# A change to a kernel

A Trainium2 kernel in raw Bass. Each change is traced through the code before it is run; then its result is given, and at the end why.

## The inputs

From the reference program:

~~~python
D_MODEL = 1024
BATCH = 1
SEQ = 128
DEPTH = 2
DEC_BATCH = 1
DEC_SEQ = 256
PAST_LEN = 128
GRID_W = 64
HEAD_DIM = 64
A_HEADS = 6
A_WIDTH = A_HEADS * HEAD_DIM
LORA_W = 64
LORA_A = 64
LORA_G = 128
N_DIR = 2
DECAY_SCALE = 0.606531
B_Q_HEADS = 6
B_KV_HEADS = 2
B_WIDTH = B_Q_HEADS * HEAD_DIM
KV_WIDTH = B_KV_HEADS * HEAD_DIM
ROPE_THETA = 10000.0
Q_BLOCK = 128
POOL_WINDOWS = (2, 4, 8, 16)
C_GROUPS = 4
C_GROUP_W = 64
C_WIDTH = C_GROUPS * C_GROUP_W
MIX_WIDTH = A_WIDTH + B_WIDTH + C_WIDTH
IN_SPLITS = (A_WIDTH, A_WIDTH, A_WIDTH, N_DIR * LORA_W, N_DIR * LORA_A, LORA_G,
             B_WIDTH, KV_WIDTH, KV_WIDTH, C_WIDTH)
IN_COLS = sum(IN_SPLITS)
N_GROUPS = 4
EXP_PER_GROUP = 4
N_EXPERTS = N_GROUPS * EXP_PER_GROUP
TOP_K_INNER = 2
D_EXPERT = 256
ALPHA = (2 * DEPTH) ** 0.25
BETA = (8 * DEPTH) ** -0.25
LN_EPS = 1e-5
GN_EPS = 64e-5
QK_EPS = 1e-6
kernel_name = "hybrid_rwkv7_gqa_pool_hmoe_diffusion_step"
F32 = jnp.float32
~~~

The reference program's inputs, by name, type and shape:

~~~text
x_prompt: float32 [1, 128, 1024]
x_sample: float32 [1, 256, 1024]
state_rwkv: float32 [1, 2, 2, 6, 64, 64]
cache_k: float32 [1, 2, 128, 2, 64]
cache_v: float32 [1, 2, 128, 2, 64]
c: float32 [1, 1024]
c_ctx: float32 [1024]
w_in: float32 [2, 1024, 2432]
w_out: float32 [2, 1024, 1024]
w_mod: float32 [2, 1024, 6144]
b_mod: float32 [2, 6144]
ln1_g: float32 [2, 1024]
ln1_b: float32 [2, 1024]
ln2_g: float32 [2, 1024]
ln2_b: float32 [2, 1024]
rw_w0: float32 [2, 2, 384]
rw_w2: float32 [2, 2, 64, 384]
rw_a0: float32 [2, 2, 384]
rw_a2: float32 [2, 2, 64, 384]
rw_g2: float32 [2, 128, 384]
rw_kk: float32 [2, 384]
rw_ka: float32 [2, 384]
rw_rk: float32 [2, 6, 64]
rw_gn_g: float32 [2, 384]
rw_gn_b: float32 [2, 384]
q_norm: float32 [2, 64]
k_norm: float32 [2, 64]
pool_w: float32 [2, 4, 64, 64]
pool_scale: float32 [2, 256]
rt_grp_w: float32 [2, 1024, 4]
rt_grp_b: float32 [2, 4]
rt_exp_w: float32 [2, 1024, 16]
rt_exp_b: float32 [2, 16]
moe_w1: float32 [2, 16, 1024, 256]
moe_w3: float32 [2, 16, 1024, 256]
moe_w2: float32 [2, 16, 256, 1024]
~~~

## The kernel

This version passes the check below. Parts that the changes do not touch are left out, as marked.

~~~python
from contextlib import ExitStack
import numpy as np
import concourse.bass as bass
from concourse import mybir
ALU = mybir.AluOpType
ACT = mybir.ActivationFunctionType
AX = mybir.AxisListType
F32 = mybir.dt.float32
U8 = mybir.dt.uint8
P = 128
DEPTH = 2
D = 1024
KT = D // P
SEQ, DEC = 128, 256
T = SEQ + DEC
NT = T // P
GRID_W = 64
HD = 64
AH = 6
NJ = AH // 2
# ... lines 21 to 26 left out
ALPHA = (2 * DEPTH) ** 0.25
# ... lines 28 to 34 left out
SLOT = 4096
IN_COLS = ((1536, 512), (2048, 384), (768, 384), (1152, 384), (0, 384), (384, 384))
OUT_TILES = (3, 3, 2)
N_MOD = 12
# ... lines 39 to 47 stand in the diff
PLACE = {item: n for n, item in enumerate(ORDER)}
N_PAR_DMAS = 19
CTILE = 32
FRONT = 19 + 12 + 4 + NJ + NJ
# ... lines 52 to 55 left out
def landed_value(n):
    return sum(16 * item_dmas(ORDER[m]) for m in range(n % RING, n + 1, RING))
def constants():
    f = np.float32
    ident = np.eye(P, dtype=f)
    ones_d = np.full((P, P), 1.0 / D, f)
    head_ones = np.kron(np.eye(2), np.ones((HD, HD))).astype(f)
# ... lines 63 to 77 left out
    def band(length):
        out = np.zeros((4, length, length), f)
        tt = np.arange(length)
        for g, w in enumerate(POOL_WINDOWS):
            lo, hi = np.clip(tt - w // 2, 0, length), np.clip(tt + w // 2, 0, length)
# ... lines 83 to 88 left out
    s, tt = np.arange(P)[:, None], np.arange(P)[None, :]
# ... lines 90 to 103 left out
def build(nc, a, out):
    y_prompt, y_sample, new_state, new_k, new_v = out
    with ExitStack() as ctx:
        def sb(name, shape, dt=F32):
            return ctx.enter_context(nc.sbuf_tensor(name, shape, dt))
        def sem(name):
            return ctx.enter_context(nc.semaphore(name))
        bank = [ctx.enter_context(nc.psum_tensor(f"bank{i}", [P, 512], F32)) for i in range(8)]
        n_mats = a["mats"].shape[1]
        cst = sb("cst", [P, n_mats])
# ... lines 114 to 117 left out
        ident, ones_d, head_ones, rot = const(P), const(P), const(P), const(P)
        rope_cos, rope_sin = const(DEC), const(DEC)
# ... lines 120 to 123 left out
        lev = sb("lev", [P, LEVELS, 3, P], U8)
        ones_row = sb("ones_row", [1, P])
        eps = sb("eps", [P, 3])
        h = sb("h", [P, KT, T])
        u = sb("u", [P, KT, T])
        mixed = u
        ring = sb("ring", [P, RING, SLOT])
        par = sb("par", [P, DEPTH, NPAR])
# ... lines 132 to 137 stand in the diff
        lora_a2 = sb("lora_a2", [P, NJ * P])
        lora_g2 = sb("lora_g2", [P, NJ * P])
        pool_w = sb("pool_w", [P, 2, HD])
        route_w = sb("route_w", [P, KT, 20])
        route_b = sb("route_b", [1, 20])
# ... lines 143 to 149 stand in the diff
            n = int(np.prod(shape))
            v = region[:, off[0]:off[0] + n]
            off[0] += n
            assert off[0] <= REGION, off[0]
            if len(shape) == 2:
                v = v.rearrange("p (a b) -> p a b", a=shape[0])
            if len(shape) == 3:
                v = v.rearrange("p (a b c) -> p a b c", a=shape[0], b=shape[1])
            return v
        r_t = view(NJ, T)
# ... lines 160 to 164 left out
        lo_g = view(T)
        v_tok = view(NT, NJ * P)
# ... lines 167 to 174 left out
        scaled = view(4, NJ, 2 * P)
        tok_m = view(2, NJ, 2 * P)
        lmasks = view(3, 4, P)
# ... lines 178 to 184 stand in the diff
        off[0] = shared
        k_t = view(NJ, T)
        lo_w = view(T)
        lo_a = view(T)
        qk = view(4, T)
# ... lines 190 to 192 left out
        vp = view(NT, T)
        ckt = view(P)
        kh_out = view(P)
        stat = view(3, 18)
        pool_d = view(2, T)
        bands = view(4 * SEQ + 8 * DEC)
# ... lines 199 to 201 left out
        prob = qk_s[:, 0:2, :]
# ... lines 203 to 240 left out
        khead_mm, rot_mm, ckt_mm = sem("khead_mm"), sem("rot_mm"), sem("ckt_mm")
# ... lines 242 to 247 left out
        modt_mm = sem("modt_mm")
# ... lines 249 to 252 left out
        head_cp, cond_up, front_cp = sem("head_cp"), sem("cond_up"), sem("front_cp")
        kh_cp, ckt_cp, prob_up, pt_cp, o_cp = sem("kh_cp"), sem("ckt_cp"), sem("prob_up"), sem("pt_cp"), sem("o_cp")
# ... lines 255 to 258 left out
        modr_cp, modt_cp = sem("modr_cp"), sem("modt_cp")
# ... lines 260 to 263 left out
        set_up, mod_up, u_up = sem("set_up"), sem("mod_up"), sem("u_up")
        qk_sq, kk_sq, qk_up, qkr_up, max_up, pn_up = (sem("qk_sq"), sem("kk_sq"), sem("qk_up"), sem("qkr_up"),
                                                      sem("max_up"), sem("pn_up"))
        rot_up = sem("rot_up")
# ... lines 268 to 276 left out
        def tc(t):
            return slice(t * P, (t + 1) * P)
        def both(m):
# ... lines 280 to 285 stand in the diff
            return bank[b][:, :].rearrange("p (q n) -> p q n", q=4)
        XL = 2 * NJ * (LEVELS - 2) + NJ
        def xi(l, s, k, j, which):
            base = (l * 3 + s) * XL
            if k < LEVELS - 1:
                return base + (k - 1) * 2 * NJ + 2 * j + which + 1
            return base + (LEVELS - 2) * 2 * NJ + j + 1
        def used(n):
            kind, l, i = ORDER[n]
            if kind == "mod":
                return mod_mm, N_MOD * l + i + 1
# ... lines 297 to 303 left out
        def skip(eng, jn, per_job):
            for s, per in per_job:
                eng.wait_ge(s, per * jn)
                eng.sem_inc(s, per)
        block = ctx.enter_context(nc.Block())
        @block.sync
        def _(sp):
            def item(n, first_expert=None):
# ... lines 312 to 317 left out
                def halves(dst, src):
                    k = dst.shape[1] // 2
                    sp.dma_start(dst[:, 0:k], src[:, 0:k]).then_inc(landed, 16)
                    sp.dma_start(dst[:, k:2 * k], src[:, k:2 * k]).then_inc(landed, 16)
# ... lines 322 to 324 left out
                elif kind == "in" and i == 0:
                    lo, n_cols = IN_COLS[0]
                    dst = w.rearrange("p (c n) -> p c n", c=KT)
                    src = a["w_in"][l].rearrange("(c p) n -> p c n", p=P)[:, :, lo:lo + n_cols]
                    for hq in range(GRP * KVH):
                        to = P * (hq % GRP) + HD * (hq // GRP)
                        sp.dma_start(dst[:, :, to:to + HD], src[:, :, hq * HD:(hq + 1) * HD]).then_inc(landed, 16)
                    sp.dma_start(dst[:, :, T:n_cols], src[:, :, T:n_cols]).then_inc(landed, 16)
                elif kind == "in":
                    lo, n_cols = IN_COLS[i]
                    halves(w[:, 0:KT * n_cols].rearrange("p (c n) -> p c n", c=KT),
                           a["w_in"][l].rearrange("(c p) n -> p c n", p=P)[:, :, lo:lo + n_cols])
                elif kind == "out":
                    lo = P * sum(OUT_TILES[:i])
                    n_cols = P * OUT_TILES[i]
                    dst = w[:, 0:KT * n_cols].rearrange("p (c n) -> p c n", c=KT)
                    src = a["w_out"][l][:, lo:lo + n_cols]
                    sp.dma_start(dst[:, 0:NJ], src[0:NJ * P].rearrange("(c p) n -> p c n", p=P)).then_inc(landed, 16)
                    for g in range(KVH):
                        lo_r = NJ * P + g * GRP * HD
                        sp.dma_start(dst[g * HD:(g + 1) * HD, NJ:2 * NJ],
                                     src[lo_r:lo_r + GRP * HD].rearrange("(c p) n -> p c n", p=HD)).then_inc(landed, 16)
                    sp.dma_start(dst[:, 2 * NJ:KT],
                                 src[2 * NJ * P:D].rearrange("(c p) n -> p c n", p=P)).then_inc(landed, 16)
# ... lines 349 to 366 left out
            while n < len(ORDER):
# ... lines 368 to 380 left out
                with sp.Else():
                    for m in range(JOB_ITEMS):
                        slot = slot_in[(n + m) % RING]
                        sp.wait_ge(slot, landed_value(n + m - RING))
                        sp.sem_inc(slot, landed_value(n + m) - landed_value(n + m - RING))
                n += JOB_ITEMS
        @block.gpsimd
        def _(pool):
            pool.dma_start(level, a["level"]).then_inc(level_in, 16)
            for l in range(DEPTH):
# ... lines 391 to 407 left out
                for d in range(2):
                    for e in range(2):
                        src = a["state_rwkv"][0, l, d].rearrange("(j e) v k -> e v j k", e=2)[e]
                        pool.dma_start(state_nat[e * HD:(e + 1) * HD, :, d, e * HD:(e + 1) * HD], src).then_inc(small_in, 16)
                pool.wait_ge(u_up, 2 * KT * l + KT)
                pool.dma_start(bands, a["bands"]).then_inc(bands_in, 16)
                pool.wait_ge(front_cp, FRONT * l + 5)
                pool.dma_start(new_v[0, l].rearrange("t h c -> t (h c)"), vp[:, 0, 0:P]).then_inc(v_out, 16)
                pool.wait_ge(kh_cp, l + 1)
                pool.dma_start(new_k[0, l].rearrange("t h c -> t (h c)"), kh_out).then_inc(k_out, 16)
                for s in range(3):
# ... lines 419 to 426 left out
                    for m in (x_m, xt_m):
                        for j in range(NJ):
                            if s > 0 and m is xt_m:
                                pool.wait_ge(sa_mm, NJ * (n - 1) + j + 1)
                            pool.tensor_copy(m[:, j], ident.unsqueeze(1).broadcast_to([P, 4, P])).then_inc(x_init, 1)
                pool.wait_ge(so_cp, 2 * (l + 1))
                for d in range(2):
                    for e in range(2):
                        dst = new_state[0, l, d].rearrange("(j e) v k -> e v j k", e=2)[e]
                        pool.dma_start(dst, state_out[e * HD:(e + 1) * HD, :, d, e * HD:(e + 1) * HD]).then_inc(s_out, 16)
# ... lines 437 to 445 left out
        def _(pe):
# ... lines 447 to 450 left out
            def attention(l):
                def unit(i):
                    return i // AH, i % AH
                def scores(i):
# ... lines 455 to 469 stand in the diff
                    n = 18 * l + i
                    pe.wait_ge(pn_up, n + 1)
                    if i >= 2:
                        pe.wait_ge(pt_cp, n - 1)
                    for c in range(1 if t == 0 else 3):
                        last = pe.transpose(bank[2 + i % 2][:, tc(c)], prob[:, i % 2, tc(c)], ident)
                    last.then_inc(pt_mm, 1)
                def outs(i):
# ... lines 478 to 481 left out
                    dst = bank[4 + t][g * HD:(g + 1) * HD, tc(j)]
                    if t == 0:
                        values = [vp[:, 0, g * HD:(g + 1) * HD]]
                    else:
                        values = [vp[:, 1, g * HD:(g + 1) * HD], vp[:, 2, g * HD:(g + 1) * HD],
                                  ctx_v[:, g * HD:(g + 1) * HD]]
                    for c, vals in enumerate(values):
# ... lines 489 to 498 stand in the diff
                        outs(i - 2)
            def pooling(l):
                pe.wait_ge(o_cp, 3 * l + 3)
                pe.wait_ge(bands_in, 16 * (l + 1))
                for c in range(2):
                    for g in range(2):
                        dst = bank[6 + c][g * HD:(g + 1) * HD, :]
                        src = slice(P + (2 * c + g) * HD, P + (2 * c + g + 1) * HD)
                        pe.matmul(dst[:, 0:P], vp[:, 0, src], band_p[:, 2 * c + g, :], start=True, stop=True)
                        for k in range(2):
                            last = pe.matmul(dst[:, P:T], vp[:, 1 + k, src], band_s[:, 2 * (2 * c + g) + k, :],
                                             start=(k == 0), stop=(k == 1))
                    last.then_inc(pool_mm, 1)
                for c in range(2):
                    pe.wait_ge(pool_cp, 2 * l + c + 1)
                    for g in range(2):
                        rows_g = slice(g * HD, (g + 1) * HD)
# ... lines 516 to 518 left out
            def rwkv_step(l, s):
# ... lines 520 to 581 left out
                if l + 1 < DEPTH:
                    pe.wait_ge(modt_cp, N_MOD * (l + 1) + 4 * (s + 1))
# ... lines 584 to 621 left out
                def outputs(j):
# ... lines 623 to 627 left out
                    for d in range(2):
# ... lines 629 to 631 left out
                        for e in range(2):
# ... lines 633 to 635 left out
                            pe.matmul(bank[b][rows_e, tc(d)], v_tok[:, t, j * P + e * HD:j * P + (e + 1) * HD],
                                      masks_of[j][:, 2, 2 * d + e, :], start=False, stop=True, skip_group_check=True)
                        dst = bank[b][:, tc(2 + d)]
                        pe.matmul(dst, tok_m[:, 1, j, tc(d)], v_tok[:, t, tc(j)], start=True, stop=False,
# ... lines 640 to 653 left out
                if s == 0:
                    pe.wait_ge(state_up, NJ * n + NJ)
                    for d2 in range(2):
                        for q in range(3):
# ... lines 658 to 679 stand in the diff
                    pe.wait_ge(ready, per(c))
                    last = pe.matmul(bank[4 + which][:, 0:T], ones_d, src[:, c, :], start=(c == 0), stop=(c == KT - 1))
                last.then_inc(ln_mm, 1)
            pe.wait_ge(cst_in, 16)
            pe.wait_ge(par_in, 16 * N_PAR_DMAS)
            for l in range(DEPTH):
                pe.transpose(bank[l][:, 0:n_par(l)], rows[0:n_par(l), l, :],
                             ident[0:n_par(l), 0:n_par(l)]).then_inc(head_mm, 1)
            pe.wait_ge(x_in_s, 16 * NT)
            for t in range(NT):
                for half in range(2):
                    for q in range(4):
                        last = pe.transpose(bank[2 + 2 * t + half][:, tc(q)], x_in[:, t, tc(4 * half + q)], ident)
                    last.then_inc(head_mm, 1)
            for l in range(DEPTH):
# ... lines 695 to 702 stand in the diff
                n_front = [0]
# ... lines 704 to 709 stand in the diff
                    return bank[b]
                for c in range(KT):
                    pe.wait_ge(u_up, 2 * KT * l + c + 1)
                for i in range(len(IN_COLS)):
# ... lines 714 to 719 stand in the diff
                                last_c = pe.matmul(dst[:, 0:n_cols], u[:, c, tc(m)], w[:, c, :],
                                                   start=(c == 0), stop=(c == KT - 1))
                            else:
# ... lines 723 to 728 stand in the diff
                            dst = front_bank()
                            pe.matmul(dst[:, 0:T], head_ones, qk_s[:, m, :], start=True, stop=True).then_inc(front_mm, 1)
                        pe.wait_ge(small_in, 16 * SMALL * (l + 1))
                        pe.transpose(bank[7][:, 0:P], ctx_k[:, :], ident).then_inc(ckt_mm, 1)
                    if i == 3:
                        pe.wait_ge(qk_up, l + 1)
                        pe.wait_ge(ckt_cp, l + 1)
                        pe.transpose(bank[7][:, 0:P], qk[:, 3, 0:P], ident).then_inc(khead_mm, 1)
                    if i >= 4:
                        if i == 4:
                            pe.wait_ge(kh_cp, l + 1)
                        else:
                            pe.wait_ge(rot_up, 2 * l + 1)
                        for m in range(2):
                            last_c = pe.matmul(bank[7][:, m * DEC:(m + 1) * DEC], rot, qk[:, 2 * (i - 4) + m, P:T],
# ... lines 744 to 750 stand in the diff
                            pe.matmul(dst[:, 0:T], w2[d * HD:(d + 1) * HD, tc(j)], lo[d * HD:(d + 1) * HD, :],
                                      start=True, stop=True).then_inc(front_mm, 1)
                pe.wait_ge(kk_sq, l + 1)
# ... lines 754 to 756 left out
                for j in range(NJ):
                    dst = front_bank()
                    for t in range(NT):
                        last = pe.transpose(dst[:, tc(t)], v_tok[:, t, tc(j)], ident)
                    last.then_inc(front_mm, 1)
                pe.wait_ge(front_cp, FRONT * (l + 1))
# ... lines 763 to 773 left out
                for j in range(NJ):
                    pe.matmul(bank[3 + j][:, 0:T], lora_g2[:, tc(j)], lo_g, start=True, stop=True).then_inc(g_mm, 1)
# ... lines 776 to 910 left out
        def _(act):
            def copy(dst, src):
                return act.activation(dst, src, ACT.Copy)
            def row(at_row, n, src, cols=P, to=0, layers=DEPTH):
                act.dma_start(rows[at_row:at_row + n, 0:layers, to:to + cols],
                              src.rearrange("l (a b) -> a l b", b=cols)).then_inc(par_in, 16)
            act.dma_start(cst[:, :], a["mats"]).then_inc(cst_in, 16)
            for s, name in enumerate(("c_ctx", "c")):
                src = a[name].rearrange("(k p) -> k p", p=P) if s == 0 else a[name][0].rearrange("(k p) -> k p", p=P)
                act.dma_start(rows[COND + KT * s:COND + KT * (s + 1), 0, :], src).then_inc(par_in, 16)
# ... lines 921 to 931 left out
            for at_row, name in ((QN, "q_norm"), (KN, "k_norm")):
                for e in range(2):
                    row(at_row, 1, a[name], HD, e * HD)
            for t in range(NT):
                src = a["x_prompt"][0] if t == 0 else a["x_sample"][0, (t - 1) * P:t * P]
                act.dma_start(x_in[:, t, :], src).then_inc(x_in_s, 16)
            for l in range(DEPTH):
                act.wait_ge(head_mm, l + 1)
                copy(par[:, l, 0:n_par(l)], bank[l][:, 0:n_par(l)]).then_inc(head_cp, 1)
            act.wait_ge(head_cp, 1)
            for k in range(KT):
                both_conds = par[:, 0, COND:COND + 2 * KT].rearrange("p (s k) -> p k s", s=2)[:, k, :].unsqueeze(1).broadcast_to([P, CTILE // 2, 2])
                last = act.activation(cond[:, k, :].rearrange("p (r s) -> p r s", s=2), both_conds, ACT.Silu)
            last.then_inc(cond_up, 1)
            for g in range(2 * NT):
                t, half = g // 2, g % 2
# ... lines 948 to 994 stand in the diff
                            n += 1
                for j in range(NJ):
                    act.activation(y_t[:, j, :], arrived(n), ACT.Sqrt).then_inc(front_cp, 1)
                    n += 1
                for j in range(NJ):
                    copy(v_t[:, j, :], arrived(n)).then_inc(front_cp, 1)
                    n += 1
            def attention(l):
                def width(i):
                    return P if i < AH else T
                def exps(i):
                    n = 18 * l + i
# ... lines 1007 to 1013 stand in the diff
                    n = 18 * l + i
                    act.wait_ge(pt_mm, n + 1)
                    if i >= 2:
                        act.wait_ge(o_mm, n - 1)
                    copy(prob_t[:, i % 2, 0:width(i)], bank[2 + i % 2][:, 0:width(i)]).then_inc(pt_cp, 1)
                def heads(t):
                    act.wait_ge(o_mm, 18 * l + AH * (t + 1))
                    copy(mixed[:, NJ:2 * NJ, tc(t)],
# ... lines 1022 to 1037 left out
            def rwkv_step(l, s):
# ... lines 1039 to 1056 left out
                for k in range(1, LEVELS):
# ... lines 1058 to 1062 left out
                    for j in range(NJ):
                        act.wait_ge(t_mm, (n * (LEVELS - 1) + k - 1) * NJ + j + 1)
                        copy(t_m[:, j], bank4(j)).then_inc(t_cp, 1)
# ... lines 1066 to 1068 left out
                for j in range(NJ):
                    act.wait_ge(rhs_mm, NJ * n + j + 1)
                    copy(r_s, bank[6][:, 0:2 * P]).then_inc(rhs_cp, 1)
                    act.wait_ge(sa_mm, NJ * n + j + 1)
                    copy(sa_s, bank[7][:, 0:2 * P]).then_inc(sa_cp, 1)
# ... lines 1074 to 1089 left out
            for l in range(DEPTH):
                front(l)
                attention(l)
                for c in range(2):
                    act.wait_ge(pool_mm, 2 * l + c + 1)
                    copy(pool_d[:, c, :], bank[6 + c][:, 0:T]).then_inc(pool_cp, 1)
                for c in range(2):
                    act.wait_ge(poolw_mm, 2 * l + c + 1)
                    act.activation(mixed[:, 2 * NJ + c, :], bank[6 + c][:, 0:T], ACT.Copy,
                                   scale=par[:, l, PSC + c:PSC + c + 1]).then_inc(poolw_cp, 1)
                act.wait_ge(rates_up, 2 * NJ * (l + 1))
                act.activation(edge, centre, ACT.Exp, scale=-DECAY).then_inc(edge_up, 1)
# ... lines 1102 to 1109 left out
                for j in range(NJ):
                    act.wait_ge(gn_mm, 2 * NJ * l + NJ + j + 1)
                    act.activation(gn_r[:, j, :], bank[j][:, 0:T], ACT.Sqrt, bias=eps[:, 1:2],
                                   scale=1.0 / HD).then_inc(gn_rt, 1)
                norm(l, 0)
                for g in range(2 * NT):
                    t, half = g // 2, g % 2
                    act.wait_ge(utok_mm, 2 * NT * l + g + 1)
                    copy(u_tok[:, t, 512 * half:512 * half + 512], bank[g][:, :]).then_inc(utok_cp, 1)
                act.wait_ge(d_up, 2 * l + 1)
                act.activation(g4[1], g4[0], ACT.Exp).then_inc(gexp_up, 1)
                act.wait_ge(d_up, 2 * l + 2)
                act.activation(g1[1], g1[0], ACT.Exp).then_inc(e2_up, 1)
                def prepared(job):
                    jn, b = JOBS * l + job, job % 2
                    for half in range(2):
                        act.wait_ge(xg_mm, 2 * jn + half + 1)
                        copy(xs[:, b, 4 * half:4 * half + 4, :], bank4(2 + half)).then_inc(xg_cp, 1)
                    act.wait_ge(misc_mm, jn + 1)
                    copy(sel_t[:, b, :], bank[7][:, 0:T])
                    copy(gates[:, b, :], bank[7][:, T:T + EPG]).then_inc(misc_cp, 1)
# ... lines 1131 to 1136 left out
                def turned(job, j):
                    act.wait_ge(ht_mm, EPG * (JOBS * l + job) + j + 1)
                    copy(hid[:, job % 2, 2 * j:2 * j + 2, :], bank4(4)[:, 0:2, :]).then_inc(ht_cp, 1)
                def down(job):
                    jn = JOBS * l + job
                    act.wait_ge(down_mm, 2 * jn + 2)
                    for half in range(2):
                        copy(ys[:, 512 * half:512 * half + 512], bank[5 + half][:, :]).then_inc(ys_cp, 1)
# ... lines 1145 to 1167 left out
            for g in range(2 * NT):
                t, half = g // 2, g % 2
                act.wait_ge(tail_mm, g + 1)
                copy(y_out[:, t, 512 * half:512 * half + 512], bank[g][:, :]).then_inc(tail_cp, 1)
        @block.vector
        def _(dve):
            steps = [0]
            def mark(ins):
                steps[0] += 1
                ins.then_inc(vec_step, 1)
                return steps[0]
            def after(n=None):
                dve.wait_ge(vec_step, steps[0] if n is None else n)
            def link(ins):
                mark(ins)
                after()
            tt, ts, stt = dve.tensor_tensor, dve.tensor_scalar, dve.scalar_tensor_tensor
            dve.memset(eps[:, 0:1], QK_EPS)
            dve.memset(eps[:, 1:2], GN_EPS)
            dve.memset(eps[:, 2:3], LN_EPS / ALPHA ** 2)
            dve.memset(ones_row[:, :], 1.0)
# ... lines 1189 to 1194 stand in the diff
                    for g, (lo, hi) in enumerate(STREAMS):
                        last = ts(u[:, c, lo:hi], h[:, c, lo:hi], mod[:, base + 8 + c, g:g + 1],
                                  mod[:, base + c, g:g + 1], ALU.mult, ALU.add)
                    last.then_inc(u_up, 1)
            def residual(l, c, base, psum, done):
                for g, (lo, hi) in enumerate(STREAMS):
                    last = stt(h[:, c, lo:hi], psum[:, lo:hi], mod[:, base + c, g:g + 1], h[:, c, lo:hi],
                               ALU.mult, ALU.add)
                last.then_inc(done, 1)
            def norm(l, which):
                n = 2 * l + which
                g0, b0 = ((LN1G, LN1B), (LN2G, LN2B))[which]
# ... lines 1207 to 1213 left out
                for c in range(KT):
                    mark(stt(h[:, c, :], h[:, c, :], par[:, l, g0 + c:g0 + c + 1], rstd, ALU.mult, ALU.mult))
                for c in range(KT):
                    after(first_step + c + 1)
                    ts(h[:, c, :], h[:, c, :], par[:, l, b0 + c:b0 + c + 1], None, ALU.add).then_inc(h_up, 1)
                dve.wait_ge(h_up, KT * (n + 1))
            def front(l):
                base = FRONT * l
                dve.wait_ge(front_cp, base + 4)
                tt(qk_s, qk, qk, ALU.mult).then_inc(qk_sq, 1)
                dve.memset(run[:, :, 0:1], 0.0)
                dve.wait_ge(front_cp, base + 14)
# ... lines 1226 to 1232 left out
                for m in range(2):
                    dve.wait_ge(rot_mm, 2 * l + m + 1)
                    tt(qk_s[:, 2 * m:2 * m + 2, P:T], bank[7][:, :].rearrange("p (m n) -> p m n", m=2),
                       rope_sin.unsqueeze(1).broadcast_to([P, 2, DEC]), ALU.mult).then_inc(rot_up, 1)
                dve.wait_ge(rot_up, 2 * (l + 1))
                tt(qk[:, :, P:T], rs[:, :, P:T], qk_s[:, :, P:T], ALU.add).then_inc(qkr_up, 1)
                dve.wait_ge(front_cp, base + 23)
# ... lines 1240 to 1243 left out
            def decays(l, d, j):
                dve.wait_ge(front_cp, FRONT * l + 35)
                lo = 9 * d + 3 * j
                for t in range(NT):
                    src = rate[:, d, j, tc(t)]
                    last = dve.tensor_tensor_scan(run[:, lo + t, 1:P + 1], src, src, 0.0, ALU.add, ALU.max)
                mark(last)
                mark(ts(kd_t[:, d, j, :], b_t[:, d, j, :], par[:, l, KAP + j:KAP + j + 1],
                        one_less_ka[:, j:j + 1], ALU.mult, ALU.add))
                after(steps[0] - 1)
                link(ts(centre[:, lo:lo + NT], run[:, lo:lo + NT, P], 0.5, None, ALU.mult))
                tt(run[:, lo:lo + NT, :], run[:, lo:lo + NT, :],
                   centre[:, lo:lo + NT].unsqueeze(2).broadcast_to([P, NT, P + 1]), ALU.subtract).then_inc(rates_up, 1)
                mark(tt(kd_t[:, d, j, :], kd_t[:, d, j, :], k_t[:, j, :], ALU.mult))
            def removal(l, j):
                dve.wait_ge(front_cp, FRONT * l + 38)
                mark(tt(kr[:, j, :], kd_t[:, 0, j, :], kd_t[:, 1, j, :], ALU.add))
                link(ts(y_t[:, j, :], y_t[:, j, :], 1e-12, None, ALU.max))
                link(dve.reciprocal(y_t[:, j, :], y_t[:, j, :]))
                link(tt(kk_t[:, j, :], kk_t[:, j, :], y_t[:, j, :], ALU.mult))
                for d in range(2):
                    mark(tt(b_t[:, d, j, :], b_t[:, d, j, :], kk_t[:, j, :], ALU.mult))
                stt(kr[:, j, :], r_t[:, j, :], par[:, l, RKP + j:RKP + j + 1], kr[:, j, :],
                    ALU.mult, ALU.mult).then_inc(bonus_in, 1)
            def attention(l):
# ... lines 1269 to 1275 stand in the diff
                    dve.wait_ge(prob_up, 18 * l + i + 1)
                    link(dve.reciprocal(stat[:, 2, i:i + 1], stat[:, 1, i:i + 1]))
                    ts(prob[:, i % 2, 0:w], prob[:, i % 2, 0:w], stat[:, 2, i:i + 1], None, ALU.mult).then_inc(pn_up, 1)
# ... lines 1279 to 1287 left out
            def scaled_first(l, s):
                n = l * 3 + s
                dve.wait_ge(exp_up, 6 * n + 4)
                for d in range(2):
                    t = tiles(s)[d]
                    mark(tt(scaled[:, 3, :, tc(d)], scaled[:, 2, :, tc(d)], kd_t[:, d, :, tc(t)], ALU.mult))
# ... lines 1294 to 1365 left out
            def heads_norm(l):
                for j in range(NJ):
                    dve.wait_ge(gn_mm, 2 * NJ * l + j + 1)
                    stt(y_t[:, j, :], bank[j][:, 0:T], -1.0 / HD, y_t[:, j, :], ALU.mult, ALU.add).then_inc(gn_c, 1)
# ... lines 1370 to 1380 left out
            def route(l):
                gd, ge, gm, ls, oh1, oh2, gtmp = g4[:7]
                (p1e, e2, mx, s_g, m1, m2, mw, den, p1, p2, rank, rank1, more, at_over, code, is_over, base_t) = g1
                nb, upto, base, here, ids, plan_f = row4
# ... lines 1385 to 1463 left out
            def experts(l):
# ... lines 1465 to 1473 left out
                def add(job):
# ... lines 1475 to 1480 left out
                for job in range(NG):
                    for j in range(EPG):
                        hidden(job, j)
                        if j == 0 and job > 0:
                            add(job - 1)
                    if job + 2 < NG:
                        choose(l, job + 2)
                add(NG - 1)
                dve.wait_ge(plan_up, l + 1)
                count = dve.value_load(plan[0:1, 0:1], min_val=0, max_val=2)
                for over in range(2):
                    job = OVER + over
                    with dve.If(count > over):
                        choose(l, job)
                        for j in range(EPG):
                            hidden(job, j)
                        add(job)
# ... lines 1498 to 1517 stand in the diff
                    tt(v_t[:, j, :], v_t[:, j, :], bank[j][:, 0:T], ALU.mult).then_inc(bonus_up, 1)
                dve.wait_ge(poolw_cp, 2 * (l + 1))
                dve.wait_ge(v_out, 16 * (l + 1))
# ... lines 1521 to 1536 left out
OUTPUTS = ((1, SEQ, D), (1, DEC, D), (1, DEPTH, 2, AH, HD, HD), (1, DEPTH, SEQ, KVH, HD), (1, DEPTH, SEQ, KVH, HD))
# ... lines 1538 to 1549 left out
~~~

## The check

Each version is built for the chip and then run in the instruction-level simulator with its race detector on. The run must end, and the outputs must be finite and agree with the reference within bounds. A version can fail by a data race, a semaphore race, a deadlock, NaN or inf, wrong values, a read of memory that it has not written, or a refusal by the build. The simulator fills memory that was never written with NaN and refuses most reads of bytes that still belong to an earlier tile.

## Change 1, to the kernel above

~~~diff
--- before.py
+++ after.py
@@ -39,9 +39,12 @@
 JOBS = NG + 2
 OVER = NG
 JOB_ITEMS = EPG + 2
-ORDER = [("mod", 0, i) for i in range(N_MOD)]
+MOD_FIRST = 4
+ORDER = [("mod", 0, i) for i in range(MOD_FIRST)]
 for _l in range(DEPTH):
-    ORDER += [("in", _l, i) for i in range(len(IN_COLS))]
+    for _i in range(len(IN_COLS)):
+        ORDER += [("in", _l, _i)] + ([("mod", 0, MOD_FIRST + _i)] if _l == 0 else [])
+    ORDER += [("mod", 0, i) for i in range(MOD_FIRST + len(IN_COLS), N_MOD)] if _l == 0 else []
     ORDER += [("mod", _l + 1, i) for i in range(N_MOD)] if _l + 1 < DEPTH else []
     ORDER += [("out", _l, i) for i in range(len(OUT_TILES))]
     ORDER += [("job", _l, i) for i in range(JOBS * JOB_ITEMS)]
@@ -132,6 +135,7 @@
         cond = sb("cond", [P, KT, CTILE])
         mod = sb("mod", [P, 48, 2])
         mod_raw = sb("mod_raw", [P, 48, 2])
+        mod_row = sb("mod_row", [P, P])
         plan = sb("plan", [1, 4], mybir.dt.int32)
         one_less_ka = sb("one_less_ka", [P, NJ])
         lora_w2 = sb("lora_w2", [P, NJ * P])
@@ -143,7 +147,7 @@
         ctx_k = sb("ctx_k", [P, P])
         ctx_v = sb("ctx_v", [P, P])
         state_nat = sb("state_nat", [P, NJ, 2, P])
-        REGION = 28300
+        REGION = 28184
         region = sb("region", [P, REGION])
         off = [0]
         def view(*shape):
@@ -178,7 +182,6 @@
         masks_of = (lmasks, at_m, t_m)
         r_s = view(2 * P)
         sa_s = view(2 * P)
-        mod_row = view(P)
         s_t = view(NJ, 2, P)
         s_hat = view(NJ, 2, P)
         s_new = view(2, P)
@@ -280,6 +283,8 @@
             return m.unsqueeze(2).broadcast_to([P, 2, 2, P])
         def n_par(l):
             return NPAR if l == 0 else COND
+        def score_bank(i):
+            return bank[(0, 1, 7)[i % 3]]
         def quad(ap):
             return ap.rearrange("p (d e) n -> p d e n", d=2)
         def bank4(b):
@@ -455,15 +460,16 @@
                     t, hq = unit(i)
                     j, g = hq % GRP, hq // GRP
                     n = 18 * l + i
-                    if i >= 2:
-                        pe.wait_ge(prob_up, n - 1)
-                        pe.wait_ge(max_up, n - 1)
+                    if i >= 3:
+                        pe.wait_ge(prob_up, n - 2)
+                        pe.wait_ge(max_up, n - 2)
+                    dst = score_bank(i)
                     q = qk[g * HD:(g + 1) * HD, j, tc(t)]
                     if t == 0:
-                        last = pe.matmul(bank[i % 2][:, 0:P], q, qk[g * HD:(g + 1) * HD, 3, 0:P], start=True, stop=True)
+                        last = pe.matmul(dst[:, 0:P], q, qk[g * HD:(g + 1) * HD, 3, 0:P], start=True, stop=True)
                     else:
-                        pe.matmul(bank[i % 2][:, 0:DEC], q, qk[g * HD:(g + 1) * HD, 3, P:T], start=True, stop=True)
-                        last = pe.matmul(bank[i % 2][:, DEC:T], q, ckt[g * HD:(g + 1) * HD, :], start=True, stop=True)
+                        pe.matmul(dst[:, 0:DEC], q, qk[g * HD:(g + 1) * HD, 3, P:T], start=True, stop=True)
+                        last = pe.matmul(dst[:, DEC:T], q, ckt[g * HD:(g + 1) * HD, :], start=True, stop=True)
                     last.then_inc(score_mm, 1)
                 def turn(i):
                     t, _ = unit(i)
@@ -489,10 +495,12 @@
                         last = pe.matmul(dst, vals, prob_t[:, i % 2, tc(c)], start=(c == 0), stop=(c == len(values) - 1))
                     last.then_inc(o_mm, 1)
                 pe.wait_ge(qkr_up, l + 1)
+                pe.wait_ge(modt_cp, N_MOD * (l + 1))
                 pe.wait_ge(ckt_cp, l + 1)
+                scores(0)
                 for i in range(18 + 2):
-                    if i < 18:
-                        scores(i)
+                    if i + 1 < 18:
+                        scores(i + 1)
                     if 1 <= i <= 18:
                         turn(i - 1)
                     if i >= 2:
@@ -658,22 +666,22 @@
                             jd = 3 * d2 + q
                             last = pe.transpose(bank[6 + d2][:, tc(q)], s_t[:, jd // 2, jd % 2, :], ident)
                         last.then_inc(so_mm, 1)
-            def mod_rows(l, i):
+            def mod_rows(l, i, dst=bank[6]):
                 m = N_MOD * l + i
                 w = item_in("mod", l, i).rearrange("p (c n) -> p c n", c=KT)
                 if m > 0:
                     pe.wait_ge(modr_cp, m)
                 for c in range(KT):
                     for q in range(4):
-                        last = pe.matmul(bank[6][CTILE * q:CTILE * (q + 1), 0:P], cond[:, c, :], w[:, c, tc(q)],
+                        last = pe.matmul(dst[CTILE * q:CTILE * (q + 1), 0:P], cond[:, c, :], w[:, c, tc(q)],
                                          start=(c == 0), stop=(c == KT - 1))
                 last.then_inc(mod_mm, 1)
-            def mod_turn(l, i):
+            def mod_turn(l, i, lo=0):
                 m = N_MOD * l + i
                 pe.wait_ge(modr_cp, m + 1)
                 if m > 0:
                     pe.wait_ge(modt_cp, m)
-                pe.transpose(bank[7][:, 0:P], mod_row, ident).then_inc(modt_mm, 1)
+                pe.transpose(bank[7][:, lo:lo + P], mod_row[:, :], ident).then_inc(modt_mm, 1)
             def norm_sums(l, which, ready, per):
                 src = h if which == 0 else sq
                 for c in range(KT):
@@ -695,8 +703,8 @@
                 if l == 0:
                     pe.wait_ge(cond_up, 1)
                     pe.wait_ge(head_cp, 8)
-                    for i in range(N_MOD + 1):
-                        if i < N_MOD:
+                    for i in range(MOD_FIRST + 1):
+                        if i < MOD_FIRST:
                             mod_rows(0, i)
                         if i >= 1:
                             mod_turn(0, i - 1)
@@ -704,6 +712,8 @@
                 def front_bank():
                     n = FRONT * l + n_front[0]
                     b = n_front[0] % 7
+                    if n_front[0] == 6 and l == 0:
+                        pe.wait_ge(modr_cp, MOD_FIRST)
                     if n_front[0] >= 7:
                         pe.wait_ge(front_cp, n - 6)
                     n_front[0] += 1
@@ -714,6 +724,17 @@
                     n_cols = IN_COLS[i][1]
                     w = item_in("in", l, i)[:, 0:KT * n_cols].rearrange("p (c n) -> p c n", c=KT)
                     for m in range(4 if i == 0 else 3):
+                        if l == 0 and m == 1:
+                            if i == 3:
+                                pe.wait_ge(ckt_cp, 1)
+                            if i == 4:
+                                pe.wait_ge(kh_cp, 1)
+                            if i == 5:
+                                pe.wait_ge(rot_up, 1)
+                            pe.wait_ge(modt_cp, MOD_FIRST + i)
+                            mod_rows(0, MOD_FIRST + i, bank[7])
+                        if l == 0 and m == 2:
+                            mod_turn(0, MOD_FIRST + i, P)
                         dst = front_bank()
                         for c in range(KT):
                             if i in (1, 2):
@@ -723,6 +744,8 @@
                                 last_c = pe.matmul(dst[:, 0:T], w[:, c, tc(m)], u[:, c, :],
                                                    start=(c == 0), stop=(c == KT - 1))
                         last_c.then_inc(front_mm, 1)
+                    if l == 0:
+                        pe.wait_ge(modt_cp, MOD_FIRST + i + 1)
                     if i == 2:
                         pe.wait_ge(qk_sq, l + 1)
                         for m in range(4):
@@ -744,7 +767,13 @@
                                                start=True, stop=True)
                         last_c.then_inc(rot_mm, 1)
                 for d in range(2):
+                    if l == 0:
+                        pe.wait_ge(rot_up, 2)
+                        pe.wait_ge(modt_cp, MOD_FIRST + len(IN_COLS) + d)
+                        mod_rows(0, MOD_FIRST + len(IN_COLS) + d, bank[7])
                     for j in range(NJ):
+                        if l == 0 and j == 1:
+                            mod_turn(0, MOD_FIRST + len(IN_COLS) + d, P)
                         for w2, lo in ((lora_w2, lo_w), (lora_a2, lo_a)):
                             dst = front_bank()
                             pe.wait_ge(front_cp, FRONT * l + 16)
@@ -948,47 +977,53 @@
                 act.wait_ge(head_mm, DEPTH + g + 1)
                 copy(h[:, 4 * half:4 * half + 4, tc(t)], bank4(2 + g)).then_inc(head_cp, 1)
             act.wait_ge(set_up, 1)
-            def mod_rows(l, i):
+            def mod_rows(l, i, src=bank[6]):
                 act.wait_ge(mod_mm, N_MOD * l + i + 1)
                 if N_MOD * l + i > 0:
                     act.wait_ge(modt_mm, N_MOD * l + i)
-                copy(mod_row, bank[6][:, 0:P]).then_inc(modr_cp, 1)
-            def mod_turned(l, i):
+                copy(mod_row[:, :], src[:, 0:P]).then_inc(modr_cp, 1)
+            def mod_turned(l, i, lo=0):
                 act.wait_ge(modt_mm, N_MOD * l + i + 1)
+                if l > 0:
+                    act.wait_ge(mod_up, l)
                 copy(mod_raw[:, 4 * i:4 * i + 4, :],
-                     bank[7][:, 0:P].rearrange("p (m s) -> p m s", m=4)[:, :, 0:2]).then_inc(modt_cp, 1)
-            for i in range(N_MOD):
+                     bank[7][:, lo:lo + P].rearrange("p (m s) -> p m s", m=4)[:, :, 0:2]).then_inc(modt_cp, 1)
+            for i in range(MOD_FIRST):
                 mod_rows(0, i)
                 mod_turned(0, i)
             def front(l):
                 def arrived(n):
                     act.wait_ge(front_mm, FRONT * l + n + 1)
                     return bank[n % 7][:, 0:T]
-                jobs = [(qk[:, m, :], ACT.Copy) for m in range(4)]
-                jobs += [(vp[:, t, :], ACT.Copy) for t in range(NT)]
-                jobs += [(v_tok[:, t, :], ACT.Copy) for t in range(NT)]
-                lows = [(lo_w, ACT.Tanh), (lo_a, ACT.Copy), (lo_g, ACT.Sigmoid)]
-                rest = [(r_t[:, j, :], ACT.Copy) for j in range(NJ)]
-                rest += [(k_t[:, j, :], ACT.Copy) for j in range(NJ)]
                 n = 0
-                for dst, func in jobs:
-                    act.activation(dst, arrived(n), func).then_inc(front_cp, 1)
-                    n += 1
+                def rest_of_mod(k, m):
+                    if l == 0 and m == 1:
+                        mod_rows(0, MOD_FIRST + k, bank[7])
+                    if l == 0 and m == 2:
+                        mod_turned(0, MOD_FIRST + k, P)
+                def evacuate(k, jobs):
+                    nonlocal n
+                    for m, (dst, func) in enumerate(jobs):
+                        rest_of_mod(k, m)
+                        act.activation(dst, arrived(n), func).then_inc(front_cp, 1)
+                        n += 1
+                evacuate(0, [(qk[:, m, :], ACT.Copy) for m in range(4)])
+                evacuate(1, [(vp[:, t, :], ACT.Copy) for t in range(NT)])
+                evacuate(2, [(v_tok[:, t, :], ACT.Copy) for t in range(NT)])
                 for m in range(4):
                     act.activation(rs[:, m, :], arrived(n), ACT.Sqrt, bias=eps[:, 0:1], scale=1.0 / HD).then_inc(front_cp, 1)
                     n += 1
                 act.wait_ge(ckt_mm, l + 1)
                 copy(ckt, bank[7][:, 0:P]).then_inc(ckt_cp, 1)
-                for dst, func in lows:
-                    act.activation(dst, arrived(n), func).then_inc(front_cp, 1)
-                    n += 1
+                evacuate(3, [(lo_w, ACT.Tanh), (lo_a, ACT.Copy), (lo_g, ACT.Sigmoid)])
                 act.wait_ge(khead_mm, l + 1)
                 copy(kh_out, bank[7][:, 0:P]).then_inc(kh_cp, 1)
-                for dst, func in rest:
-                    act.activation(dst, arrived(n), func).then_inc(front_cp, 1)
-                    n += 1
+                evacuate(4, [(r_t[:, j, :], ACT.Copy) for j in range(NJ)])
+                evacuate(5, [(k_t[:, j, :], ACT.Copy) for j in range(NJ)])
                 for d in range(2):
+                    rest_of_mod(len(IN_COLS) + d, 1)
                     for j in range(NJ):
+                        rest_of_mod(len(IN_COLS) + d, j + 1 if j else 0)
                         for dst, col in ((rate, W0), (b_t, A0)):
                             act.activation(dst[:, d, j, :], arrived(n), ACT.Sigmoid,
                                            bias=par[:, l, col + 3 * d + j:col + 3 * d + j + 1]).then_inc(front_cp, 1)
@@ -1007,7 +1042,7 @@
                     act.wait_ge(max_up, n + 1)
                     if i >= 2:
                         act.wait_ge(pt_mm, n - 1)
-                    act.activation(prob[:, i % 2, 0:width(i)], bank[i % 2][:, 0:width(i)], ACT.Exp,
+                    act.activation(prob[:, i % 2, 0:width(i)], score_bank(i)[:, 0:width(i)], ACT.Exp,
                                    bias=stat[:, 0, i:i + 1], scale=HD ** -0.5,
                                    accum_out=stat[:, 1, i:i + 1]).then_inc(prob_up, 1)
                 def turned(i):
@@ -1189,6 +1224,17 @@
             dve.memset(state_nat[:, :, :, :], 0.0).then_inc(set_up, 1)
             dve.wait_ge(level_in, 16)
             link(dve.tensor_copy(lev[:, :, :, :].rearrange("p a b n -> p (a b n)"), level))
+            def finish_mod(l, lo, hi):
+                link(tt(mod[:, lo:hi, :], mod_raw[:, lo:hi, :],
+                        par[:, l, lo:hi].unsqueeze(2).broadcast_to([P, hi - lo, 2]), ALU.add))
+                for base in (0, 24):
+                    if lo <= base + 8 < hi:
+                        mark(ts(mod[:, base + 8:base + 16, :], mod[:, base + 8:base + 16, :], 1.0, None, ALU.add))
+                    if lo <= base + 16 < hi:
+                        mark(ts(mod[:, base + 16:base + 24, :], mod[:, base + 16:base + 24, :], 1.0 / ALPHA, None, ALU.mult))
+                after()
+                if hi == 48:
+                    dve.sem_inc(mod_up, 1)
             def modulate(l, which):
                 base = 24 * which
                 for c in range(KT):
@@ -1269,7 +1315,7 @@
                 def maxima(i):
                     w = P if i < AH else T
                     dve.wait_ge(score_mm, 18 * l + i + 1)
-                    link(dve.tensor_reduce(stat[:, 2, i:i + 1], bank[i % 2][:, 0:w], AX.X, ALU.max, negate=True))
+                    link(dve.tensor_reduce(stat[:, 2, i:i + 1], score_bank(i)[:, 0:w], AX.X, ALU.max, negate=True))
                     ts(stat[:, 0, i:i + 1], stat[:, 2, i:i + 1], HD ** -0.5, None, ALU.mult).then_inc(max_up, 1)
                 def normal(i):
                     w = P if i < AH else T
@@ -1498,20 +1544,22 @@
                     with dve.Else():
                         skip(dve, JOBS * l + job, ((sel_up, 1), (hid_up, EPG), (z2_up, KT)))
             for l in range(DEPTH):
-                dve.wait_ge(modt_cp, N_MOD * (l + 1))
-                dve.wait_ge(head_cp, 8)
-                link(tt(mod[:, :, :], mod_raw[:, :, :],
-                        par[:, l, 0:48].unsqueeze(2).broadcast_to([P, 48, 2]), ALU.add))
-                for which in range(2):
-                    lo = 24 * which
-                    mark(ts(mod[:, lo + 8:lo + 16, :], mod[:, lo + 8:lo + 16, :], 1.0, None, ALU.add))
-                    mark(ts(mod[:, lo + 16:lo + 24, :], mod[:, lo + 16:lo + 24, :], 1.0 / ALPHA, None, ALU.mult))
+                if l == 0:
+                    dve.wait_ge(modt_cp, MOD_FIRST)
+                    dve.wait_ge(head_cp, 8)
+                    finish_mod(0, 0, 16)
+                else:
+                    dve.wait_ge(modt_cp, N_MOD * (l + 1))
+                    finish_mod(l, 0, 48)
                 link(ts(one_less_ka[:, :], par[:, l, KAP:KAP + NJ], -1.0, 1.0, ALU.mult, ALU.add))
                 if l == 0:
                     dve.wait_ge(cst_in, 16)
                 modulate(l, 0)
                 front(l)
                 attention(l)
+                if l == 0:
+                    dve.wait_ge(modt_cp, N_MOD)
+                    finish_mod(0, 16, 48)
                 for j in range(NJ):
                     dve.wait_ge(bonus_mm, NJ * l + j + 1)
                     dve.wait_ge(front_cp, FRONT * (l + 1))
~~~

### Trace

1. The hunks, in order.
 - `ORDER`: `("mod",0,4..9)` are interleaved with `("in",0,0..5)`. Mods 10 and 11 follow, and the length is unchanged.
 - `mod_row` becomes its own SBUF tensor. `REGION` goes from 28300 to 28184 and the view is removed.
 - `score_bank`: scores rotate over banks 0, 1, 7. PE `scores` waits are relaxed from i-2 to i-3, and scores(i+1) is issued one trip earlier.
 - PE `mod_rows` and `mod_turn` gain a bank and a column offset. Only 4 mod items run before the front; 8 run inside it in bank 7.
 - ACT `front` is regrouped with `evacuate` and `rest_of_mod`; `mod_turned` waits on `mod_up` when l > 0.
 - DVE `finish_mod` splits the work into columns 0:16 and 16:48 for layer 0, and increments `mod_up`. `maxima` uses `score_bank`.

2. Item order. PE takes mod 0..3, then in0, and at m == 1 mod 4, while in0 is held through m = 3. Next come in1, mod 5, up to in5, mod 9, then mods 10 and 11 in the `d` loop. This is exactly the new `ORDER`. Could the ring fill with in0 still held? Mod 4 is the next item, so two slots suffice. A mod slot is released by `mod_mm` at `N_MOD * l + i + 1`, and PE increments it in the order 1..12. The branch of `used` for "in" is left out, but the count of `front_mm` is unchanged. The ring lookup goes through `PLACE` and `landed_value`, both computed from `ORDER`, and job items keep their indices. Closed.

3. Space. The first layout loses 128 floats and `REGION` drops 116, so the kernel grows by 12 floats, 48 bytes per partition. Whether another layout exceeds 28184 is decided by views that are left out; the total cannot be formed. Separate storage is needed, since `mod_row` is now written while the front fills region views such as `rate`. Its first writer is the ACT copy, and PE reads it after `modr_cp`.

4. Early mods. PE runs `mod_rows(0,0..3)` into bank 6 and turns each into bank 7. `head_cp >= 8` covers both parameter banks and the six x transposes in banks 2 to 7. The first front use of bank 6 is n_front = 6, after `modr_cp >= 4`. ACT's copies deliver `modt_cp` = 4.

5. Front trip i = 0. Matmul m = 0 fills bank 0. At m = 1 PE waits `modt_cp >= 4` and `modr_cp >= 4`, then writes bank 7 columns 0:128, giving `mod_mm` = 5. ACT evacuates n = 0, waits `mod_mm >= 5` and `modt_mm >= 4`, and copies, giving `modr_cp` = 5. PE m = 1 goes to bank 1. At m = 2 PE waits `modr_cp >= 5` and transposes to columns 128:256; ACT evacuates n = 1, then reads it, giving `modt_cp` = 5. Do PE and ACT meet in bank 7? PE's front banks are n % 7, never 7, and `pe.wait_ge(modt_cp, MOD_FIRST + i + 1)` closes the trip. The Trainium skill's PSUM page makes any bank × quadrant overlap a collision; every handover here has a semaphore on the engine instruction.

6. Do mods meet the other users of bank 7?
 - i = 2: the `ctx_k` transpose follows `modt_cp >= 7`. ACT reads it into `ckt`; i = 3, m = 1 waits `ckt_cp >= 1`.
 - i = 3: the khead transpose follows `modt_cp >= 8`; i = 4 waits `kh_cp >= 1`.
 - i = 4: the rot matmuls cover 512 columns after `modt_cp >= 9`; i = 5, m = 1 waits `rot_up >= 1`, DVE's read.
 - i = 5: the second rot follows `modt_cp >= 10`; the `d` loop waits `rot_up >= 2`.
 - d = 0: mod 10 needs `modt_cp >= 10`. d = 1: mod 11 needs 11. Mod 11's read has no wait inside the front, but the printed later front banks avoid 7, and attention waits for 12. Closed.

7. Does one of these waits form a cycle? ACT copies `ckt` after the four `rs` jobs, whose matmuls PE issued at i = 2, and before `evacuate(3)`; the wait at i = 3 is met. `kh_cp` comes before `evacuate(4)`. `rot_up >= 1` needs DVE past `front_cp >= 14`, and the printed wait for 23 comes after both rots. At i = 5, m = 1 already 21 front matmuls are issued; DVE lines 1226 to 1232 are left out. At d = 0 all of k is issued, so 23 is reachable. No cycle in the printed lines.

8. ACT's `d` loop. `rest_of_mod(6+d, 1)` copies rows before j = 0. For j = 0 the argument is 0, for j = 1 it is 2 (turned), for j = 2 it is 3. PE turns at j == 1 before its matmuls. These match. Counts of n: 4+3+3+4+3+3+3+12+3+3 = 41, equal to `FRONT` = 19+12+4+3+3. `nonlocal n` binds to `front`'s n.

9. Modulation values. `finish_mod(0,0,16)` reads mods 0..3, columns 0:16, after `modt_cp >= 4`. For base 0, 8 lies in range, giving +1; 16 does not. `modulate(0,0)` needs only 0:16. `finish_mod(0,16,48)`: base 0 scales 16:24, base 24 adds one to 32:40 and scales 40:48. Nothing is doubled. The VectorE page warns that same-engine read-after-write needs a semaphore; `link` and the final `after()` supply it. ACT's writes to `mod_raw` 16:48 are disjoint from the early read.

10. Overwriting `mod_raw` for layer 1. DVE now reads 16:48 after attention(0), while ACT writes layer 1's mods in the rwkv steps. `act.wait_ge(mod_up, l)` with l = 1 needs one increment, from `dve.sem_inc(mod_up, 1)` behind `after()`. A sequencer increment is not a completion signal by itself, says the PSUM page; here `after()` waits for the reads first. The second increment follows `modt_cp >= 24`, hence ACT's last such wait. No other `mod_up` use is printed.

11. Attention. `scores(0)` is issued before the loop in bank 0, and trip 0 issues scores 1 in bank 1; trip 1 issues scores 2 in bank 7 and turn(0). Trip 2 issues scores 3 in bank 0, waiting for `prob_up` and `max_up` of n-2 = 1, meaning unit 0. Trip 8 issues scores 9 in bank 0 behind unit 6, the last user. Trip 16 issues scores 17 in bank 7 behind unit 14 (14 % 3 = 2). DVE and ACT use the same `score_bank`. Can PE stall? scores(i+1) needs exps(i-2), which needs `pt_mm` of unit i-4, turned at trip i-3. Heads(0) needs outs(5) at trip 7; before it scores(8) needs only exps(5). ACT's and DVE's loop order is left out, but turn(6) in that trip already needs exps(6), so nothing later is demanded.

12. Neighbours of bank 7. At entry, rot reads are closed by `qkr_up`, mod 11 by `modt_cp >= 12`, and `ckt` by `ckt_cp`. For l = 1, 24 mods are turned in layer 0's rwkv steps. Turns use banks 2, 3 and outs 4..6. At exit pooling writes banks 6 and 7 after `o_cp >= 3l+3`, which follows every exp.

13. Weighing. No fault was found. The riskiest new access is the write of mod rows into bank 7 between the ckt, khead and rot uses; `ckt_cp`, `kh_cp` and `rot_up` waits close it, as does `modt_cp` at attention. The open residue is the region bound and the left-out DVE lines. The forecast is that the version passes.

Verdict before the run: it passes the check (chance of passing: 85 in 100).

### Result

The version passed the check.

## Why change 1 passed

A near version failed with a data race:

~~~text
PsumBankConflict: PSUM bank conflict (core 0): PE WRITE(bank7) and the earlier Activation READ(bank7) both use PSUM bank 7, partitions 0-31, and nothing orders them: the earlier instruction is Activation instruction #68 and engine PE is only synchronized with Activation instructions through #62.
Prior Instruction I-7405 : ACT Activation wait:S[ckt_mm]>=1 out=[dt.float32@region_set+21942:[[28184, 128], [1, 128]]] in=[dt.float32@bank7_set:[[512, 128], [1, 128]], 0, 1, 0] func=ActivationFunctionType.Copy  update:S[ckt_cp]++1
[cut]
~~~

From that version to this one:

~~~diff
--- before.py
+++ after.py
@@ -726,4 +726,6 @@
                     for m in range(4 if i == 0 else 3):
                         if l == 0 and m == 1:
+                            if i == 3:
+                                pe.wait_ge(ckt_cp, 1)
                             if i == 4:
                                 pe.wait_ge(kh_cp, 1)
~~~

The easiest place to break was bank 7 at `i == 3`, `m == 1`. At the end of `i == 2`, PE transposes `ctx_k` into columns 0:128, and ACT reads them with `copy(ckt, bank[7][:, 0:P]).then_inc(ckt_cp, 1)`. `mod_rows(0, MOD_FIRST + i, bank[7])` then writes those columns, so `pe.wait_ge(ckt_cp, 1)` must come first.

The near version lacks only that wait. Its message names a PE write of bank 7 against ACT instruction #68, identified by its wait on `ckt_mm` and its increment of `ckt_cp`, with PE synchronized only through #62. The code gives the same gap. PE's latest tie is `modt_cp >= 7`, the read of mod 6. After it ACT runs one `v_tok` copy, four `rs` activations and the `ckt` copy: six instructions, #63 to #68. `front_bank` at n_front 14 waits only for `front_cp >= 8`, and `mod_rows` for `modr_cp >= 7`, both earlier. The later `ckt_cp` wait before the khead transpose comes too late.

The deciding rule, in the message and the Trainium skill's PSUM page: two engines on one bank and quadrant need an order. Before the change that khead wait preceded the first reuse of bank 7. The later uses are fenced by `kh_cp`, `rot_up` and `modt_cp`.

The trace in hindsight. The forecast was right. Step 6 decided it: it names `ckt_cp >= 1` before the `i = 3` mod rows, the line the near version lacks. A false detail is in step 12: "24 mods are turned in layer 0's rwkv steps". The waits there are `N_MOD * (l + 1) + 4 * (s + 1)`, or 16, 20 and 24, so 12 are turned there and 24 is the cumulative count; the conclusion stands. Step 6 also says that mod 11's read has no wait inside the front; the printed `pe.wait_ge(front_cp, FRONT * (l + 1))` covers it, since ACT issues that read before its last `front_cp` increments. The step's conclusion is unaffected. Steps 2, 3, 7 and 11 rested partly on left-out lines: the ring size and `used` for "in", the region views, the DVE lines before the rots, and ACT's and DVE's attention loops. The pass settles, for the simulator, the doubts on region space and on a cycle through the DVE lines. A run on a chip: not run.

To carry over. When extra work is slotted into a PSUM bank that other short transposes share, check before each new write that its engine is already ordered after the last read of that bank, for instance by a wait on the read's own semaphore or on that of a later compute instruction of the reading engine; a wait placed before a later write comes too late.
